# A change to a kernel

A Trainium2 kernel in Tile. Each change is traced through the code before it is run; then its result is given, and at the end why.

## The inputs

From the reference program:

~~~python
D_MODEL = 1024
BATCH = 1
SEQ = 512
DEPTH = 1
CHUNK = 64
PLE_DIM = 256
BRANCH_WIDTH = D_MODEL // 2
N_BRANCH = 4
SG_BLOCK = 128
SG_GROUPS = 4
SG_WIDTH = BRANCH_WIDTH
GLA_HEADS = 4
GLA_DK = 64
GLA_DV = BRANCH_WIDTH // GLA_HEADS
GLA_RANK = 16
GLA_TAU = 16.0
ATT_HEADS = 8
ATT_HD = BRANCH_WIDTH // ATT_HEADS
ATT_BAND = 9
MAX_REL = 256
REL_TABLE = CHUNK + MAX_REL
CONV_WIDTH = BRANCH_WIDTH
CONV_K = 31
D_FF = 4 * D_MODEL
EPS = 1e-6
NEG_INF = -1e30
IN_SPLITS = (SG_WIDTH, SG_WIDTH,
             GLA_HEADS * GLA_DK, GLA_HEADS * GLA_DK, GLA_HEADS * GLA_DV, GLA_HEADS * GLA_DV, GLA_RANK,
             ATT_HEADS * ATT_HD, ATT_HEADS * ATT_HD, ATT_HEADS * ATT_HD,
             CONV_WIDTH, CONV_WIDTH)
IN_COLS = 2 * SG_WIDTH + 2 * GLA_HEADS * GLA_DK + 2 * GLA_HEADS * GLA_DV + GLA_RANK + 3 * ATT_HEADS * ATT_HD + 2 * CONV_WIDTH
kernel_name = "hybrid_gated_branch_streaming_encoder"
_drawn_inputs = setup_inputs
def setup_inputs(seed: int = 0) -> dict:
    key = jax.random.key(seed)
    ks = iter(jax.random.split(key, 40))
    def nrm(shape, scale):
        return scale * jax.random.normal(next(ks), shape, jnp.float32)
    def gain(shape):
        return 1.0 + nrm(shape, 0.05)
    L = DEPTH
    return {
        "x": nrm((BATCH, SEQ, D_MODEL), 1.0),
        "p": nrm((DEPTH, BATCH, SEQ, PLE_DIM), 1.0),
        "norm1_g": gain((L, D_MODEL)),
        "w_in": nrm((L, D_MODEL, IN_COLS), D_MODEL ** -0.5),
        "sg_ln_g": gain((L, SG_WIDTH)),
        "sg_ln_b": nrm((L, SG_WIDTH), 0.02),
        "sg_w": nrm((L, SG_GROUPS, SG_BLOCK, SG_BLOCK), SG_BLOCK ** -0.5),
        "sg_b": 1.0 + nrm((L, SG_GROUPS, SG_BLOCK), 0.1),
        "gla_w_a2": nrm((L, GLA_RANK, GLA_HEADS * GLA_DK), GLA_RANK ** -0.5),
        "gla_b_a": nrm((L, GLA_HEADS * GLA_DK), 0.1),
        "gla_norm_g": gain((L, GLA_HEADS * GLA_DV)),
        "att_rel_bias": nrm((L, ATT_HEADS, REL_TABLE), 0.5),
        "conv_dw_w": nrm((L, CONV_K, CONV_WIDTH), CONV_K ** -0.5),
        "conv_dw_b": nrm((L, CONV_WIDTH), 0.02),
        "conv_ln_g": gain((L, CONV_WIDTH)),
        "conv_ln_b": nrm((L, CONV_WIDTH), 0.02),
        "w_branch": nrm((L, N_BRANCH, BRANCH_WIDTH, D_MODEL), BRANCH_WIDTH ** -0.5),
        "w_gate": nrm((L, N_BRANCH, D_MODEL, D_MODEL), D_MODEL ** -0.5),
        "b_gate": nrm((L, N_BRANCH, D_MODEL), 0.02),
        "w_out": nrm((L, D_MODEL, D_MODEL), D_MODEL ** -0.5),
        "norm2_g": gain((L, D_MODEL)),
        "w_ff1": nrm((L, D_MODEL, D_FF), D_MODEL ** -0.5),
        "w_ff2": nrm((L, D_FF, D_MODEL), D_FF ** -0.5),
        "norm3_g": gain((L, D_MODEL)),
        "w_ple_gate": nrm((L, D_MODEL, D_MODEL), D_MODEL ** -0.5),
        "b_ple_gate": nrm((L, D_MODEL), 0.02),
        "w_ple": nrm((L, PLE_DIM, D_MODEL), PLE_DIM ** -0.5),
        "final_g": gain((D_MODEL,)),
    }
def setup_inputs(seed=0):
    import zlib
    import numpy as np
    out = dict(_drawn_inputs(seed))
    spreads = {}
    factors = {'sg_ln_g': 4.318,
     'sg_ln_b': 21.851,
     'gla_b_a': 4.424,
     'gla_norm_g': 3.877,
     'conv_dw_b': 4.948,
     'conv_ln_g': 3.456,
     'conv_ln_b': 8.0,
     'b_gate': 8.0,
     'norm3_g': 36.272,
     'b_ple_gate': 200.0,
     'sg_b': 3.862,
     'att_rel_bias': 4.308}
    for name, (base, spread) in spreads.items():
        noise = np.random.default_rng([zlib.crc32(name.encode()), seed]).standard_normal(out[name].shape)
        drawn = base * np.exp(spread * noise) if base else spread * noise
        out[name] = __import__('jax').numpy.asarray(drawn.astype(out[name].dtype))
    for name, factor in factors.items():
        out[name] = (out[name] * factor).astype(out[name].dtype)
    return out
~~~

## The kernel

This version passes the check below.

~~~python
from contextlib import ExitStack
import concourse.bass as bass
import concourse.tile as tile
from concourse import mybir
F32 = mybir.dt.float32
F32R = mybir.dt.float32r
I32 = mybir.dt.int32
AF = mybir.ActivationFunctionType
OP = mybir.AluOpType
PSUM = bass.MemoryType.PSUM
S = 512
D = 1024
BW = 512
EPS = 1e-6
NKD = D // 128
NKB = BW // 128
DFF = 4096
CONV_K = 31
SPLITS = (512, 512, 256, 256, 512, 512, 16, 512, 512, 512, 512, 512)
NAMES = ("sg_u", "sg_v", "g_q", "g_k", "g_v", "g_r", "g_a", "a_q", "a_k", "a_v", "c_a", "c_g")
COL = {}
_o = 0
for _n, _w in zip(NAMES, SPLITS):
    COL[_n] = _o
    _o += _w
VEC = {}
_o = 0
for _n, _w in (("n1", 8), ("n2", 8), ("n3", 8), ("dwb", 4), ("glag", 4), ("clg", 4), ("clb", 4),
               ("bg", 32), ("dww", 4 * CONV_K)):
    VEC[_n] = _o
    _o += _w
NVEC = _o
HALF0 = VEC["glag"]
W_SLOTS = 5
LEAD = 3
RAW = 4
FILL = 0.8
WARM = 4
U_SLOTS = 55
def layout():
    out = []
    tok = lambda n: [("tok", "w_in", COL[n], 512, (2 * i, 2 * i + 1), 1024) for i in range(4)]
    ch = lambda n, m: ("ch", "w_in", COL[n] + 128 * m, 1024)
    out += tok("a_v")
    out += [("gka", i, 816 if i < 2 else 544) for i in range(3)]
    out += tok("g_v")
    for m in range(4):
        out += [ch("a_q", m), ch("a_k", m)]
    for m in range(4):
        out += [ch("c_g", m), ch("c_a", m)]
    out += [ch("g_q", m) for m in range(2)]
    out += [ch("g_r", m) for m in range(4)]
    def branch(n):
        for m in range(8):
            out.append(("gate", n, m, 1024))
            if m % 2 == 0:
                out.append(("br", n, m // 2, 1024))
    branch(2)
    out += tok("sg_v")
    out += [ch("sg_u", m) for m in range(4)]
    branch(1)
    branch(0)
    branch(3)
    out += [("ch", "w_out", 128 * m, 1024) for m in range(8)]
    for g in range(4):
        out += [("ch", "w_ff1", 1024 * g + 128 * m, 1024) for m in range(8)]
        out += [("ff2", g, m, 1024) for m in range(8)]
    for half in range(2):
        out.append(("tok", "w_ple", 512 * half, 512, (0, 1), 1024))
    for half in range(2):
        out += [("tok", "w_ple_gate", 512 * half, 512, (2 * i, 2 * i + 1), 1024) for i in range(4)]
    return out
PIECES = layout()
def build(tc, x, w, vec, wa2, sgw, rows, rb, pt, out):
    nc = tc.nc
    PE, ACT, DVE, POOL = nc.tensor, nc.scalar, nc.vector, nc.gpsimd
    ctx = ExitStack()
    pool = ctx.enter_context(tc.tile_pool(name="sb", bufs=1))
    ppool = ctx.enter_context(tc.tile_pool(name="ps", bufs=1, space=PSUM))
    ctx.enter_context(tc.manual_schedule())
    cnt = [0]
    cost = {"pe": 0.0, "dve": 0.0}
    def name(p):
        cnt[0] += 1
        return f"{p}{cnt[0]}"
    def U(dt=F32, shape=(128, 512)):
        return pool.tile(list(shape), dt, tag="u", bufs=U_SLOTS, name=name("u"))
    def bank():
        return ppool.tile([128, 512], F32, tag="bank", bufs=8, name=name("b"))
    def small(n):
        return pool.tile([128, n], F32, tag=f"s{n}", bufs=8, name=name("s"))
    def size(ap):
        n = 1
        for d in ap.shape[1:]:
            n *= d
        return n
    def tt(o, a, b, op):
        cost["dve"] += 60 + 1.05 * size(o)
        return DVE.tensor_tensor(o, a, b, op=op)
    def stt(o, a, s, b, op0, op1):
        cost["dve"] += 80 + 1.05 * size(o)
        return DVE.scalar_tensor_tensor(o, a, s, b, op0=op0, op1=op1)
    def ts(o, a, s1, s2, op0, op1=None):
        cost["dve"] += 60 + 0.55 * size(o)
        if op1 is None:
            return DVE.tensor_scalar(o, a, s1, None, op0=op0)
        return DVE.tensor_scalar(o, a, s1, s2, op0=op0, op1=op1)
    def copy(o, a, **k):
        return ACT.activation(o, a, AF.Copy, **k)
    def mm(o, l, r, start, stop):
        n = max(size(r), 256)
        cost["pe"] += n / 2.4 * (1 if r.dtype == F32R else 4)
        PE.matmul(o, l, r, start=start, stop=stop)
    def transpose(o, i):
        cost["pe"] += 110
        PE.transpose(o, i, ident)
    def split(src, scale=None, ps=None):
        hi, lo = U(F32R), U(F32R)
        copy(hi, src)
        tt(lo, src, hi.bitcast(F32), OP.subtract)
        return hi, lo
    def splits(srcs):
        his, los = [U(F32R) for _ in srcs], [U(F32R) for _ in srcs]
        for hi, src in zip(his, srcs):
            copy(hi, src)
        for hi, lo, src in zip(his, los, srcs):
            tt(lo, src, hi.bitcast(F32), OP.subtract)
        return list(zip(his, los))
    def col(n, i):
        return vecs[:, VEC[n] + i:VEC[n] + i + 1]
    ident = pool.tile([128, 128], F32, name="ident")
    later = pool.tile([128, 128], F32, name="later")
    jp = pool.tile([128, 128], I32, name="jp")
    mean = pool.tile([128, 128], F32, name="mean")
    ind = pool.tile([128, 2], F32, name="ind")
    ones = pool.tile([128, 1], F32, name="ones")
    mhalf = pool.tile([128, 16], F32, name="mhalf")
    vecs = pool.tile([128, NVEC], F32, name="vecs")
    warm = U()
    raws, parts = {}, {}
    state = {"dma": 0, "split": 0}
    def load_piece():
        j = state["dma"]
        if j >= len(PIECES):
            return
        n = PIECES[j][-1]
        t = pool.tile([128, 1024], F32, tag="raw", bufs=RAW, name=name("raw"))
        for a, b in ((0, 512), (512, n)) if j == 0 else ((0, n),):
            nc.sync.dma_start(t[:, a:b], w[j, :, a:b])
        raws[j] = t
        state["dma"] += 1
    def split_piece(between=None):
        j = state["split"]
        n = PIECES[j][-1]
        t = raws.pop(j)
        hi = pool.tile([128, 1024], F32R, tag="wh", bufs=W_SLOTS, name=name("wh"))
        lo = pool.tile([128, 1024], F32R, tag="wl", bufs=W_SLOTS, name=name("wl"))
        cuts = ((0, 512), (512, n)) if j == 0 else ((0, n),)
        for a, b in cuts:
            if between is not None:
                between()
            copy(hi[:, a:b], t[:, a:b])
            tt(lo[:, a:b], t[:, a:b], hi[:, a:b].bitcast(F32), OP.subtract)
        parts[j] = (hi, lo)
        state["split"] += 1
        load_piece()
    def prefetch(last, lead, most=2):
        k = 0
        while state["split"] < len(PIECES) and state["split"] <= last + lead:
            if state["split"] > last and k >= most:
                break
            split_piece()
            k += 1
    side = []
    filler = []
    def advance(point="start"):
        for e in list(side):
            if e[2] != point:
                continue
            if e[1] > 0:
                e[1] -= 1
                continue
            try:
                r = next(e[0])
                e[1:] = (0, r) if isinstance(r, str) else (r or 0, "start")
            except StopIteration:
                side.remove(e)
    def start(g, wait=0, first=False):
        side.insert(0 if first else len(side), [g, wait, "start"])
    def fill():
        while filler and cost["dve"] < FILL * cost["pe"]:
            try:
                next(filler[0])
            except StopIteration:
                filler.pop(0)
    now = [None]
    def middle():
        prefetch(*now[0])
        advance("mid")
    def step(last, mms, evac, own=True, lead=LEAD):
        prefetch(last, 0)
        now[0] = (last, lead)
        advance()
        b = bank() if own else None
        mms(b)
        fill()
        if evac is not None:
            evac(b)
        return b
    def tok_steps(key, pieces, xs, nw, after, counts=None, lead=LEAD, every=None):
        bs = [bank() for _ in range(4)]
        k0 = 0
        for i in range(pieces):
            n = counts[i] if counts else 2
            def mms(_, i=i, n=n, k0=k0):
                for k in range(n):
                    if k == n // 2:
                        middle()
                    for tb in range(4):
                        tok_mm(bs[tb][:, :nw], base[key] + i, k, tb, xs[k0 + k], nw, k0 + k == 0, k0 + k == NKD - 1)
            step(base[key] + i, mms, None, own=False, lead=lead)
            k0 += n
        if every:
            return every(bs)
        for tb in range(4):
            after(tb, bs[tb])
    def ch_mm(b, j, xs, c0=0, width=128):
        hi, lo = parts[j]
        n = len(xs)
        sl = lambda t, k: t[:, k * width + c0:k * width + c0 + 128]
        seq = []
        for k in range(n - 1):
            seq += [(hi, k, 0), (hi, k, 1)]
        seq += [(lo, k, 0) for k in range(n - 1)]
        seq += [(hi, n - 1, 0), (hi, n - 1, 1), (lo, n - 1, 0)]
        for i, (t, k, q) in enumerate(seq):
            if i == len(seq) // 2:
                middle()
            mm(b, sl(t, k), xs[k][q], i == 0, i == len(seq) - 1)
    def tok_mm(o, j, i, tb, xk, nw, first, last, c0=0, cn=None):
        hi, lo = parts[j]
        c = slice(i * nw + c0, i * nw + c0 + (cn or nw))
        t = slice(tb * 128, tb * 128 + 128)
        mm(o, xk[0][:, t], hi[:, c], first, False)
        mm(o, xk[0][:, t], lo[:, c], False, False)
        mm(o, xk[1][:, t], hi[:, c], False, last)
    def power(ms, n):
        r = small(n)
        POOL.tensor_tensor(r, ms, mhalf[:, :n], op=OP.pow)
        return r
    def token_stats(b, ss, n=4, c0=0):
        for tb in range(4):
            mm(b[:, c0 + tb:c0 + tb + 1], ss[:, tb * 128:tb * 128 + 128], ones, True, True)
    def spread(r, c0=0):
        b = bank()
        for tb in range(4):
            transpose(b[:, tb * 128:tb * 128 + 128], r[:, c0 + tb:c0 + tb + 1].to_broadcast([128, 128]))
        return b
    def row(i):
        t = U()
        nc.sync.dma_start(t, bass.AP(tensor=rows.tensor, offset=rows.offset + i * 512, ap=[[0, 128], [1, 512]]))
        return t
    POOL.iota(jp, pattern=[[1, 128]], base=0, channel_multiplier=-1)
    DVE.memset(warm, 0.0)
    ACT.activation(ones, warm[:, 0:1], AF.Exp)
    DVE.memset(ones, 1.0)
    xs_raw = []
    def load_x():
        t = U()
        nc.sync.dma_start(t, x[len(xs_raw)])
        xs_raw.append(t)
    load_x()
    nc.sync.dma_start(vecs, vec)
    load_piece()
    load_x()
    load_x()
    load_piece()
    load_x()
    load_x()
    load_piece()
    load_x()
    load_x()
    load_x()
    load_piece()
    b = bank()
    for i in range(WARM):
        PE.matmul(b[:, 0:256], warm[:, 0:128], warm[:, 0:256], start=True, stop=True)
    DVE.tensor_scalar(ident, jp, 0.0, None, op0=OP.is_equal)
    DVE.memset(mhalf, -0.5)
    base = {}
    j = 0
    for key, n in (("a_v", 4), ("gka", 3), ("g_v", 4), ("qk", 8), ("conv", 8), ("g_q", 2), ("g_r", 4), ("br2", 12),
                   ("sg_v", 4), ("sg_u", 4), ("br1", 12), ("br0", 12), ("br3", 12), ("w_out", 8), ("ff", 64),
                   ("up", 2), ("ple0", 4), ("ple1", 4)):
        base[key] = j
        j += n
    assert j == len(PIECES)
    ss = None
    xg = []
    vb = [bank() for _ in range(4)]
    xn = []
    st = {}
    for k in range(NKD):
        def scaled(k=k):
            hi, lo = U(F32R), U(F32R)
            copy(hi, xs_raw[k], scale=col("n1", k))
            stt(lo, xs_raw[k], col("n1", k), hi.bitcast(F32), OP.mult, OP.subtract)
            xg.append((hi, lo))
        if k == 0:
            scaled()
        if k % 2 == 0 or k > 4:
            split_piece(scaled if k > 4 else None)
        if k and k <= 4 or k > 4 and len(xg) == k:
            scaled()
        sq = U()
        ACT.activation(sq, xs_raw[k], AF.Square)
        if ss is None:
            ss = sq
        else:
            n_ = U()
            POOL.tensor_tensor(n_, ss, sq, op=OP.add)
            ss = n_
        if k == NKD - 1:
            b = bank()
            token_stats(b, ss)
            ms = small(4)
            ts(ms, b[:, 0:4], 1.0 / D, EPS, OP.mult, OP.add)
            r1 = power(ms, 4)
        for tb in range(4):
            tok_mm(vb[tb], k // 2, k % 2, tb, xg[k], 512, k == 0, k == NKD - 1)
        if k == NKD - 2:
            DVE.memset(ind, 0.0)
            DVE.memset(ind[0:64, 0:1], 1.0 / 16)
            DVE.memset(ind[64:128, 1:2], 1.0 / 16)
            DVE.memset(mean, 1.0 / BW)
            DVE.tensor_scalar(later, jp, 0.0, 1.0 / 16, op0=OP.is_lt, op1=OP.mult)
            DVE.memset(later[64:128, 0:64], 0.0)
            ts(vecs[:, HALF0:], vecs[:, HALF0:], 0.5, None, OP.mult)
    av = []
    for tb in range(4):
        av.append([])
        for i in range(2):
            t = U(F32R)
            v = t.rearrange("p (h q d) -> p h q d", h=4, q=2)
            src = vb[tb][:, i * 256:i * 256 + 256].rearrange("p (h d) -> p h d", h=4)
            copy(v[:, :, 0], src, scale=r1[:, tb:tb + 1])
            stt(v[:, :, 1], src, r1[:, tb:tb + 1], v[:, :, 0].bitcast(F32), OP.mult, OP.subtract)
            av[tb].append(t)
    def normalise():
        b = spread(r1)
        r1b = U()
        copy(r1b, b)
        yield
        for k in range(0, NKD, 2):
            ts_ = [U(), U()]
            for i in range(2):
                stt(ts_[i], xs_raw[k + i], col("n1", k + i), r1b, OP.mult, OP.mult)
            xn.extend(splits(ts_))
            yield
    wa2t = pool.tile([33, 256], F32, name="wa2t")
    nc.sync.dma_start(wa2t, wa2)
    pads = []
    gk, gv, gq, gs, yb = [], [], [], [], [None] * 4
    alr = pool.tile([128, 64], F32, name="alr")
    def gla():
        b = bank()
        for tb in range(4):
            transpose(b[0:16, tb * 128:tb * 128 + 128], alr[:, tb * 16:tb * 16 + 16])
        at = U()
        POOL.memset(at[0:32], 0.0)
        copy(at[0:16], b[0:16])
        POOL.memset(at[32:33], 1.0)
        yield
        la = []
        for i in range(2):
            z = bank()
            for q in range(2):
                tb = 2 * i + q
                mm(z[:, q * 256:q * 256 + 256], at[0:33, tb * 128:tb * 128 + 128], wa2t, True, True)
            la.append(z)
        es = []
        for i in range(2):
            e = U()
            ACT.activation(e, la[i], AF.Abs)
            es.append(e)
        for e in es:
            ACT.activation(e, e, AF.Exp, scale=-1.0)
        for i in range(2):
            ACT.activation(es[i], es[i], AF.Ln, bias=1.0)
            stt(es[i], la[i], 0.0, es[i], OP.min, OP.subtract)
        la = es
        yield 1
        kd = []
        tot = bank()
        for i in range(2):
            b = bank()
            mm(b, later, la[i], True, True)
            e = U()
            ACT.activation(e, b, AF.Exp)
            tt(e, e, gk[i], OP.mult)
            kd.append(e)
        for tb in range(4):
            for pr in range(2):
                c = pr * 8 + tb * 2
                mm(tot[:, c:c + 2], la[tb // 2][:, (tb % 2) * 256 + pr * 128:(tb % 2) * 256 + pr * 128 + 128],
                   ind, True, True)
        dec = small(16)
        ACT.activation(dec, tot[:, 0:16], AF.Exp)
        yield 1
        while not pads:
            yield
        sts = []
        for c in range(8):
            tb, r0 = c // 2, 64 * (c % 2)
            b = bank()
            s = U()
            qq = [slice(pr * 256, pr * 256 + 256) for pr in range(2)]
            for pr, q in enumerate(qq):
                mm(b[:, q], kd[tb // 2][r0:r0 + 64, (tb % 2) * 256 + pr * 128:(tb % 2) * 256 + pr * 128 + 128],
                   gv[tb][r0:r0 + 64, q], True, True)
            for pr, q in enumerate(qq):
                if c:
                    stt(s[:, q], sts[-1][:, q], dec[:, pr * 8 + c:pr * 8 + c + 1], b[:, q], OP.mult, OP.add)
                else:
                    copy(s[:, q], b[:, q])
            sts.append(s)
            if c % 2:
                yield
        while len(gs) < 4:
            yield
        sqs, ys = [], []
        for h in range(4):
            pr, r0 = h // 2, 64 * (h % 2)
            o = bank()
            for c in range(8):
                mm(o[:, c * 64:c * 64 + 64], sts[c][r0:r0 + 64, pr * 256 + (h % 2) * 128:pr * 256 + (h % 2) * 128 + 128],
                   gq[pr][r0:r0 + 64, c * 64:c * 64 + 64], True, True)
            q, y = U(), U()
            ACT.activation(q, o, AF.Square)
            stt(y, o, col("glag", h), gs[h], OP.mult, OP.mult)
            sqs.append(q)
            ys.append(y)
            yield
        b = bank()
        for h in range(4):
            token_stats(b, sqs[h], c0=4 * h)
        ms = small(16)
        ts(ms, b[:, 0:16], 1.0 / 128, EPS, OP.mult, OP.add)
        r = power(ms, 16)
        yield 1
        for h in range(4):
            b = spread(r, 4 * h)
            tt(ys[h], ys[h], b, OP.mult)
            yb[h] = split(ys[h])
            if h % 2:
                yield
    start(normalise(), 0)
    def after(tb, b):
        if tb % 2 == 0:
            gk.append(U())
        copy(gk[-1][:, (tb % 2) * 256:(tb % 2) * 256 + 256], b[:, 0:256], scale=r1[:, tb:tb + 1])
        copy(alr[:, tb * 16:tb * 16 + 16], b[:, 256:272], scale=r1[:, tb:tb + 1])
    tok_steps("gka", 3, xg, 272, after, (3, 3, 2))
    start(gla(), 1, True)
    def after(tb, b):
        t = U()
        copy(t, b, scale=r1[:, tb:tb + 1])
        gv.append(t)
    tok_steps("g_v", 4, xg, 512, after)
    xg = xs_raw = None
    qs, ks_, ysum, yc = {}, {}, {}, [None] * 4
    order = (3, 2, 0, 1)
    at_q = {3: (0, 0), 2: (1, 0), 0: (1, 384), 1: (2, 0)}
    at_k = {0: (0, 0), 1: (1, 0), 3: (1, 384), 2: (2, 0)}
    def rel_load(h):
        m = U()
        nc.sync.dma_start(m, bass.AP(tensor=rb.tensor, offset=rb.offset + h * 639, ap=[[1, 128], [1, 512]]))
        rels[h] = m
    rels = {}
    for h in range(2):
        rel_load(h)
    def stacked(b, scale):
        t = pool.tile([128, 2, 512], F32R, tag="stack", bufs=6, name=name("stack"))
        for i in range(2):
            copy(t[0:64, i], b[64 * i:64 * i + 64], scale=scale)
        for i in range(2):
            stt(t[64:128, i], b[64 * i:64 * i + 64], scale, t[0:64, i].bitcast(F32), OP.mult, OP.subtract)
        return t
    def swapped(s):
        t = pool.tile([128, 2, 512], F32R, tag="stack", bufs=6, name=name("stack"))
        POOL.dma_start(t[0:64], s[64:128])
        POOL.dma_start(t[64:128], s[0:64])
        return t
    def head(h):
        hp, r0 = divmod(h, 2)
        r0 *= 64
        if h < 6:
            rel_load(h + 2)
        yield "mid"
        rel = rels.pop(h)
        POOL.memset(rel[0:64, 0:64], -1e30)
        q1, q2, k1 = (t[:, h % 2] for t in (*qs[hp], ks_[hp]))
        p = [U() for _ in range(3)]
        mx, nmx, sm, rc = small(4), small(4), small(4), small(4)
        sc = [bank() for _ in range(3)]
        def rows_of(t, b_):
            i, c = at_q[b_]
            return t[i][:, c:c + 128 * (b_ + 1)]
        for b_ in order:
            o = rows_of(sc, b_)
            n = 128 * (b_ + 1)
            tq = slice(b_ * 128, b_ * 128 + 128)
            mm(o, q1[:, tq], k1[:, 0:n], True, False)
            mm(o, q2[:, tq], k1[:, 0:n], False, True)
        for b_ in order:
            n = 128 * (b_ + 1)
            cost["dve"] += 80 + 1.05 * n
            DVE.tensor_tensor_reduce(out=rows_of(p, b_), in0=rows_of(sc, b_), in1=rel[:, 0:n][:, ::-1],
                                     scale=1.0, scalar=-3e38, op0=OP.add, op1=OP.max,
                                     accum_out=mx[:, b_:b_ + 1])
        ts(nmx, mx, -1.0, None, OP.mult)
        yield
        for b_ in order:
            pb = rows_of(p, b_)
            ACT.activation(pb, pb, AF.Exp, bias=nmx[:, b_:b_ + 1], accum_out=sm[:, b_:b_ + 1])
        yield "mid"
        DVE.reciprocal(rc, sm)
        for b_ in order:
            pb = rows_of(p, b_)
            ts(pb, pb, rc[:, b_:b_ + 1], None, OP.mult)
        yield
        tp = [bank() for _ in range(3)]
        for jb in (0, 1, 3, 2):
            i, c = at_k[jb]
            for b_ in range(jb, 4):
                transpose(tp[i][:, c + (b_ - jb) * 128:c + (b_ - jb) * 128 + 128],
                          rows_of(p, b_)[:, jb * 128:jb * 128 + 128])
        th, tl = [], []
        for i, n in ((0, 512), (1, 512), (2, 256)):
            hi, lo = U(F32R), U(F32R)
            copy(hi[:, :n], tp[i][:, :n])
            tt(lo[:, :n], tp[i][:, :n], hi[:, :n].bitcast(F32), OP.subtract)
            th.append(hi)
            tl.append(lo)
        yield
        o = bank()
        for jb in range(4):
            i, c = at_k[jb]
            n = 512 - 128 * jb
            v = av[jb][h // 4][:, (h % 4) * 128:(h % 4) * 128 + 128]
            dst = o[:, 128 * jb:512]
            mm(dst, v, th[i][:, c:c + n], jb == 0, False)
            mm(dst, v, tl[i][:, c:c + n], False, jb == 3)
        other = U()
        copy(other[r0:r0 + 64], o[64 - r0:128 - r0])
        if h % 2 == 0:
            ysum[hp] = U()
        y = ysum[hp]
        tt(y[r0:r0 + 64], o[r0:r0 + 64], other[r0:r0 + 64], OP.add)
        if h % 2:
            yc[hp] = split(y)
    j = base["qk"]
    for hp in range(4):
        def evac_q(b, hp=hp):
            t = stacked(b, 0.125)
            qs[hp] = (t, swapped(t))
        def evac_k(b, hp=hp):
            ks_[hp] = stacked(b, 1.0)
            start(head(2 * hp), 0)
            start(head(2 * hp + 1), 1)
        step(j, lambda b, j=j: ch_mm(b, j, xn), evac_q)
        step(j + 1, lambda b, j=j: ch_mm(b, j + 1, xn), evac_k)
        j += 2
    acc = [None] * 4
    yd = []
    def taps():
        for t in range(CONV_K):
            for m in range(4):
                src = pads[m][:, t:t + 512]
                wc = vecs[:, VEC["dww"] + m * CONV_K + t:VEC["dww"] + m * CONV_K + t + 1]
                if t == 0:
                    acc[m] = U()
                    ts(acc[m], src, wc, col("dwb", m), OP.mult, OP.add)
                else:
                    stt(acc[m], src, wc, acc[m], OP.mult, OP.add)
                yield
        start(conv_norm(), 0)
    def conv_norm():
        s01, s23, s = U(), U(), U()
        tt(s01, acc[0], acc[1], OP.add)
        tt(s23, acc[2], acc[3], OP.add)
        tt(s, s01, s23, OP.add)
        yield 1
        b = bank()
        mm(b, mean, s, True, True)
        for m in range(4):
            tt(acc[m], acc[m], b, OP.subtract)
        sq = []
        for m in range(4):
            q = U()
            ACT.activation(q, acc[m], AF.Square)
            sq.append(q)
        s01, s23, s = U(), U(), U()
        tt(s01, sq[0], sq[1], OP.add)
        tt(s23, sq[2], sq[3], OP.add)
        tt(s, s01, s23, OP.add)
        yield 1
        b = bank()
        token_stats(b, s)
        ms = small(4)
        ts(ms, b[:, 0:4], 1.0 / BW, EPS, OP.mult, OP.add)
        r = power(ms, 4)
        yield 1
        b = spread(r)
        rbc = U()
        copy(rbc, b)
        yield
        for m in range(4):
            z, th = U(), U()
            tt(z, acc[m], rbc, OP.mult)
            ts(z, z, col("clg", m), col("clb", m), OP.mult, OP.add)
            ACT.activation(th, z, AF.Tanh)
            y = U()
            stt(y, th, 1.0, z, OP.add, OP.mult)
            yd.append(split(y))
            if m % 2:
                yield
    j = base["conv"]
    for m in range(4):
        hold = {}
        def evac_g(b, hold=hold):
            t = U()
            ACT.activation(t, b, AF.Tanh, scale=0.5)
            hold["t"] = t
        def evac_a(b, hold=hold, m=m):
            t = pool.tile([128, 544], F32, name=f"pad{m}")
            DVE.memset(t[:, 0:CONV_K - 1], 0.0)
            stt(t[:, CONV_K - 1:CONV_K - 1 + 512], hold["t"], 1.0, b, OP.add, OP.mult)
            pads.append(t)
            if m == 3:
                filler.append(taps())
                cost["pe"] = cost["dve"] = 0.0
        step(j, lambda b, j=j: ch_mm(b, j, xn), evac_g)
        step(j + 1, lambda b, j=j: ch_mm(b, j + 1, xn), evac_a)
        j += 2
    for m in range(2):
        def evac(b):
            t = U()
            copy(t, b, scale=0.125)
            gq.append(t)
        j = base["g_q"] + m
        step(j, lambda b, j=j: ch_mm(b, j, xn), evac)
    for m in range(4):
        def evac(b):
            t = U()
            ACT.activation(t, b, AF.Tanh, scale=0.5)
            stt(t, t, 1.0, b, OP.add, OP.mult)
            gs.append(t)
        j = base["g_r"] + m
        step(j, lambda b, j=j: ch_mm(b, j, xn), evac)
    merged = [None] * 8
    def branch(n, key, ready, ys, last=False):
        while side and not ready():
            advance()
            advance("mid")
        j = base[key]
        for m in range(8):
            gj = j + (m // 2) * 3 + (0 if m % 2 == 0 else 2)
            bj = j + (m // 2) * 3 + 1
            gb = step(max(gj, bj), lambda b, gj=gj: ch_mm(b, gj, xn), None)
            def evac(b, m=m, gb=gb):
                th = U()
                ACT.activation(th, gb, AF.Tanh, scale=0.5, bias=col("bg", n * 8 + m))
                if merged[m] is None:
                    merged[m] = U()
                    stt(merged[m], th, 1.0, b, OP.add, OP.mult)
                else:
                    stt(th, th, 1.0, b, OP.add, OP.mult)
                    tt(merged[m], merged[m], th, OP.add)
                if last:
                    hi, lo = U(F32R), U(F32R)
                    copy(hi, merged[m], scale=0.5)
                    stt(lo, merged[m], 0.5, hi.bitcast(F32), OP.mult, OP.subtract)
                    merged[m] = (hi, lo)
            step(max(gj, bj), lambda b, bj=bj, m=m: ch_mm(b, bj, ys, c0=(m % 2) * 128, width=256), evac)
    branch(2, "br2", lambda: yc[3] is not None, yc)
    rowt = [row(i) for i in range(3)]
    sgt = pool.tile([128, 4, 128], F32, name="sgt")
    nc.sync.dma_start(sgt, sgw)
    POOL.memset(sgt[64:128, :, 0:64], 0.0)
    vn, su, ya = [], [], []
    def sg_norm(tb, t):
        bs, ag, sh = small(6), small(2), small(1)
        DVE.bn_stats(bs, t)
        DVE.bn_aggr(ag, bs)
        ts(sh, ag[:, 1:2], EPS, None, OP.add)
        r = power(sh, 1)
        yield
        ts(t, t, ag[:, 0:1], r, OP.subtract, OP.mult)
        POOL.tensor_tensor(t, t, rowt[0], op=OP.mult)
        POOL.tensor_tensor(t, t, rowt[1], op=OP.add)
    def sg_mix():
        yield
        for g in range(4):
            b = bank()
            for tb in range(4):
                mm(b[:, tb * 128:tb * 128 + 128], vn[tb][:, g * 128:g * 128 + 128], sgt[:, g, :], True, True)
            t = U()
            tt(t.rearrange("p (n i) -> p n i", n=4), b.rearrange("p (n i) -> p n i", n=4),
               rowt[2][:, None, g * 128:g * 128 + 128].to_broadcast([128, 4, 128]), OP.add)
            tt(t, t, su[g], OP.mult)
            ya.append(split(t))
            if g % 2:
                yield
    def after(tb, b):
        t = U()
        ACT.activation(t, b, AF.Gelu_apprx_tanh)
        vn.append(t)
        start(sg_norm(tb, t), 0)
    tok_steps("sg_v", 4, xn, 512, after)
    for m in range(4):
        def evac(b, m=m):
            t = U()
            ACT.activation(t, b, AF.Gelu_apprx_tanh)
            su.append(t)
            if m == 3:
                start(sg_mix(), 0)
        j = base["sg_u"] + m
        step(j, lambda b, j=j: ch_mm(b, j, xn), evac)
    branch(1, "br1", lambda: yb[3] is not None, yb)
    branch(0, "br0", lambda: len(ya) == 4, ya)
    xr = []
    def load_residual():
        for m in range(8):
            t = U()
            nc.sync.dma_start(t, x[m])
            xr.append(t)
            yield
    start(load_residual(), 4)
    branch(3, "br3", lambda: len(yd) == 4, yd, last=True)
    hs, hg = [], []
    ssq = {"s": None}
    def add_square(t):
        q = U()
        ACT.activation(q, t, AF.Square)
        if ssq["s"] is None:
            ssq["s"] = q
        else:
            tt(ssq["s"], ssq["s"], q, OP.add)
    def scaled_split(t, g):
        hi, lo = U(F32R), U(F32R)
        copy(hi, t, scale=g)
        stt(lo, t, g, hi.bitcast(F32), OP.mult, OP.subtract)
        return hi, lo
    for m in range(8):
        def evac(b, m=m):
            h = xr[m]
            tt(h, h, b, OP.add)
            hg.append(scaled_split(h, col("n2", m)))
            hs.append(h)
            add_square(h)
        j = base["w_out"] + m
        step(j, lambda b, j=j: ch_mm(b, j, merged), evac)
    rn = {}
    def norm_stats(key, wide):
        b = bank()
        token_stats(b, ssq["s"])
        ms = small(4)
        ts(ms, b[:, 0:4], 1.0 / D, EPS, OP.mult, OP.add)
        r = power(ms, 4)
        ssq["s"] = None
        if not wide:
            rn[key] = r
            return
        yield
        b = spread(r)
        t = U()
        copy(t, b)
        rn[key] = t
    start(norm_stats("n2", True), 1)
    held = []
    def ff_evac(b, ff):
        if "n2" not in rn:
            held.append(b)
            return
        while held:
            ff_one(held.pop(0), ff)
        ff_one(b, ff)
    def ff_one(b, ff):
        a, q = U(), U()
        stt(a, b, 0.0, rn["n2"], OP.max, OP.mult)
        ACT.activation(q, a, AF.Square)
        ff.append(split(q))
    ht = {}
    sums = {}
    def to_tokens(tb, half):
        b = bank()
        for k in range(4):
            transpose(b[:, k * 128:k * 128 + 128], hs[half * 4 + k][:, tb * 128:tb * 128 + 128])
        t = U()
        copy(t, b)
        ht[tb, half] = t
    def first_half():
        for tb in range(4):
            to_tokens(tb, 0)
            yield
    hg3 = []
    ptt, rowp = [], []
    def load_last():
        ts_ = []
        for k in range(2):
            t = U()
            nc.sync.dma_start(t, pt[k])
            ts_.append(t)
        rowp.extend(row(3 + i) for i in range(4))
        yield 1
        for t in ts_:
            ptt.append(split(t))
            yield
    for g in range(4):
        ff = []
        for m in range(8):
            j = base["ff"] + 16 * g + m
            step(j, lambda b, j=j: ch_mm(b, j, hg), lambda b: ff_evac(b, ff))
        if g == 3:
            hg = None
            start(load_last())
        for m in range(8):
            if g == 3 and m == 4:
                start(first_half(), 1)
            def evac(b, m=m):
                tt(hs[m], hs[m], b, OP.add)
                if g == 3:
                    hg3.append(scaled_split(hs[m], col("n3", m)))
                    add_square(hs[m])
            j = base["ff"] + 16 * g + 8 + m
            step(j, lambda b, j=j: ch_mm(b, j, ff), evac)
    start(norm_stats("n3", False), 1)
    ups = {}
    def up(tb, half, pj):
        u = bank()
        for k in range(2):
            tok_mm(u, pj, k, tb, ptt[k], 512, k == 0, k == 1)
        if half == 0:
            t = U()
            copy(t, u)
            u = t
        ups[tb, half] = u
    def gated(half, bs, c=slice(0, 512)):
        n = c.stop - c.start
        zs = {}
        for tb, b in bs:
            z = zs[tb] = U()[:, :n]
            stt(z, b[:, c], rn["n3"][:, tb:tb + 1], rowp[half][:, c], OP.mult, OP.add)
        for tb, _ in bs:
            ACT.activation(zs[tb], zs[tb], AF.Tanh, scale=0.5)
        for tb, _ in bs:
            stt(zs[tb], zs[tb], 1.0, ups[tb, half][:, c], OP.add, OP.mult)
        for tb, _ in bs:
            h = ht[tb, half][:, c]
            stt(h, zs[tb], 0.5, h, OP.mult, OP.add)
            a, e = small(1), small(1)
            q = U()[:, :n]
            ACT.activation(q, h, AF.Square, accum_out=a)
            ts(e, a, 1.0 / D, sums.get(tb, EPS), OP.mult, OP.add)
            sums[tb] = e
        for tb, _ in bs:
            h = ht[tb, half][:, c]
            tt(h, h, rowp[2 + half][:, c], OP.mult)
    def write(tb):
        rf = power(sums[tb], 1)
        for i in range(2):
            o = ht[tb, i]
            if i:
                ts(o, o, rf, None, OP.mult)
            else:
                copy(o, o, scale=rf)
            nc.sync.dma_start(out[0, tb * 128:tb * 128 + 128, i * 512:i * 512 + 512], o)
    def before():
        for tb in range(4):
            up(tb, 0, base["up"])
            yield
    start(before(), 0)
    tok_steps("ple0", 4, hg3, 512, None, lead=4, every=lambda bs: gated(0, list(enumerate(bs))))
    for tb in range(4):
        def mms(b, tb=tb):
            up(tb, 1, base["up"] + 1)
            to_tokens(tb, 1)
            for k in range(NKD):
                tok_mm(b, base["ple1"] + k // 2, k % 2, tb, hg3[k], 512, k == 0, k == NKD - 1)
        def evac(b, tb=tb):
            gated(1, [(tb, b)])
            if tb:
                write(tb - 1)
        if tb < 3:
            step(base["ple1"] + 3, mms, evac)
    up(3, 1, base["up"] + 1)
    to_tokens(3, 1)
    for c in (0, 256):
        b = bank()
        for k in range(NKD):
            tok_mm(b[:, c:c + 256], base["ple1"] + k // 2, k % 2, 3, hg3[k], 512, k == 0, k == NKD - 1, c, 256)
        gated(1, [(3, b)], slice(c, c + 256))
        if c == 0:
            write(2)
    write(3)
    ctx.close()
def kernel(**inputs):
    import numpy as np
    import concourse.bacc as bacc
    from concourse.bass_utils import run_bass_kernel_spmd
    a = {k: np.asarray(v) for k, v in inputs.items()}
    w_in = a["w_in"][0]
    mats = {"w_in": w_in, "w_out": a["w_out"][0], "w_ff1": a["w_ff1"][0], "w_ple": a["w_ple"][0],
            "w_ple_gate": a["w_ple_gate"][0]}
    def parts_first(m):
        return m.reshape(-1, 128, m.shape[1]).transpose(1, 0, 2)
    wp = np.zeros((len(PIECES), 128, 1024), np.float32)
    gka = parts_first(np.concatenate([w_in[:, COL["g_k"]:COL["g_k"] + 256], w_in[:, COL["g_a"]:COL["g_a"] + 16]], 1))
    for j, e in enumerate(PIECES):
        if e[0] == "tok":
            _, m, c, n, ks, _ = e
            t = parts_first(mats[m][:, c:c + n])[:, ks[0]:ks[-1] + 1]
        elif e[0] == "ch":
            _, m, c, _ = e
            t = parts_first(mats[m][:, c:c + 128])
        elif e[0] == "gka":
            t = gka[:, 3 * e[1]:3 * e[1] + 3]
        elif e[0] == "gate":
            t = parts_first(a["w_gate"][0, e[1]][:, e[2] * 128:e[2] * 128 + 128])
        elif e[0] == "br":
            t = parts_first(a["w_branch"][0, e[1]][:, e[2] * 256:e[2] * 256 + 256])
        else:
            t = parts_first(a["w_ff2"][0][e[1] * 1024:e[1] * 1024 + 1024, e[2] * 128:e[2] * 128 + 128])
        t = t.reshape(128, -1)
        wp[j, :, :t.shape[1]] = t
    cols = lambda v: v.reshape(-1, 128).T
    vec = np.concatenate([cols(a["norm1_g"][0]), cols(a["norm2_g"][0]), cols(a["norm3_g"][0]),
                          cols(a["conv_dw_b"][0]), cols(a["gla_norm_g"][0]), cols(a["conv_ln_g"][0]),
                          cols(a["conv_ln_b"][0]), cols(a["b_gate"][0]),
                          a["conv_dw_w"][0].T.reshape(4, 128, CONV_K).transpose(1, 0, 2).reshape(128, -1)], 1)
    wa2 = np.zeros((33, 256), np.float32)
    wa2[:16] = a["gla_w_a2"][0]
    wa2[32] = a["gla_b_a"][0]
    arrays = {
        "x": a["x"][0].T.reshape(8, 128, S),
        "w": wp,
        "vec": vec,
        "wa2": wa2,
        "sgw": a["sg_w"][0].transpose(2, 0, 1),
        "rows": np.concatenate([a["sg_ln_g"][0], a["sg_ln_b"][0], a["sg_b"][0].reshape(-1), a["b_ple_gate"][0],
                                a["final_g"]]).reshape(7, 512),
        "rb": np.pad(a["att_rel_bias"][0], ((0, 0), (64, 255)), mode="edge"),
        "pt": a["p"][0, 0].T.reshape(2, 128, S),
    }
    arrays = {k: np.ascontiguousarray(v) for k, v in arrays.items()}
    nc = bacc.Bacc("TRN2", target_bir_lowering=False, num_devices=1)
    args = [nc.dram_tensor(k, v.shape, F32, kind="ExternalInput").ap() for k, v in arrays.items()]
    args.append(nc.dram_tensor("out", (1, S, D), F32, kind="ExternalOutput").ap())
    with tile.TileContext(nc) as tc:
        build(tc, *args)
    r = run_bass_kernel_spmd(nc, [arrays], core_ids=[0])
    return r.results[0]["out"]
~~~

## The check

Each version is built for the chip and then run in the instruction-level simulator with its race detector on. The run must end, and the outputs must be finite and agree with the reference within bounds. A version can fail by a data race, a semaphore race, a deadlock, NaN or inf, wrong values, a read of memory that it has not written, or a refusal by the build. The simulator fills memory that was never written with NaN and refuses most reads of bytes that still belong to an earlier tile. Tile gives a tile its slot at its first write; tiles of one tag take their slots in the order in which the code first writes them, while other ready work may be reordered; a deadlock over slots is found when the kernel is built.

## Change 1, to the kernel above

~~~diff
--- before.py
+++ after.py
@@ -195,8 +195,8 @@
                 filler.pop(0)
     now = [None]
     def middle():
+        advance("mid")
         prefetch(*now[0])
-        advance("mid")
     def step(last, mms, evac, own=True, lead=LEAD):
         prefetch(last, 0)
         now[0] = (last, lead)
@@ -428,30 +428,34 @@
                 yield
         while len(gs) < 4:
             yield
-        sqs, ys = [], []
+        on = []
+        for tb in range(4):
+            o = bank()
+            for c in (2 * tb, 2 * tb + 1):
+                for h in range(4):
+                    pr, r0 = h // 2, 64 * (h % 2)
+                    mm(o[64 * (c % 2):64 * (c % 2) + 64, h * 128:h * 128 + 128],
+                       gq[pr][r0:r0 + 64, c * 64:c * 64 + 64],
+                       sts[c][r0:r0 + 64, pr * 256 + (h % 2) * 128:pr * 256 + (h % 2) * 128 + 128], True, True)
+            q, t = U(), U()
+            ms = small(4)
+            ACT.activation(q, o, AF.Square)
+            cost["dve"] += 600
+            DVE.tensor_reduce(ms, q.rearrange("p (h e) -> p h e", h=4), axis=mybir.AxisListType.X, op=OP.add)
+            ts(ms, ms, 1.0 / 128, EPS, OP.mult, OP.add)
+            r = power(ms, 4)
+            tt(t.rearrange("p (h e) -> p h e", h=4), o.rearrange("p (h e) -> p h e", h=4),
+               r[:, :, None].to_broadcast([128, 4, 128]), OP.mult)
+            on.append(t)
+            yield
+        yield
         for h in range(4):
-            pr, r0 = h // 2, 64 * (h % 2)
-            o = bank()
-            for c in range(8):
-                mm(o[:, c * 64:c * 64 + 64], sts[c][r0:r0 + 64, pr * 256 + (h % 2) * 128:pr * 256 + (h % 2) * 128 + 128],
-                   gq[pr][r0:r0 + 64, c * 64:c * 64 + 64], True, True)
-            q, y = U(), U()
-            ACT.activation(q, o, AF.Square)
-            stt(y, o, col("glag", h), gs[h], OP.mult, OP.mult)
-            sqs.append(q)
-            ys.append(y)
-            yield
-        b = bank()
-        for h in range(4):
-            token_stats(b, sqs[h], c0=4 * h)
-        ms = small(16)
-        ts(ms, b[:, 0:16], 1.0 / 128, EPS, OP.mult, OP.add)
-        r = power(ms, 16)
-        yield 1
-        for h in range(4):
-            b = spread(r, 4 * h)
-            tt(ys[h], ys[h], b, OP.mult)
-            yb[h] = split(ys[h])
+            b = bank()
+            for tb in range(4):
+                transpose(b[:, tb * 128:tb * 128 + 128], on[tb][:, h * 128:h * 128 + 128])
+            y = U()
+            stt(y, b, col("glag", h), gs[h], OP.mult, OP.mult)
+            yb[h] = split(y)
             if h % 2:
                 yield
     start(normalise(), 0)
@@ -854,6 +858,9 @@
             stt(z, b[:, c], rn["n3"][:, tb:tb + 1], rowp[half][:, c], OP.mult, OP.add)
         for tb, _ in bs:
             ACT.activation(zs[tb], zs[tb], AF.Tanh, scale=0.5)
+        if half and c.start == 0:
+            for tb, _ in bs:
+                tt(ht[tb, 0], ht[tb, 0], rowp[2], OP.mult)
         for tb, _ in bs:
             stt(zs[tb], zs[tb], 1.0, ups[tb, half][:, c], OP.add, OP.mult)
         for tb, _ in bs:
@@ -862,11 +869,10 @@
             a, e = small(1), small(1)
             q = U()[:, :n]
             ACT.activation(q, h, AF.Square, accum_out=a)
+            if half:
+                tt(h, h, rowp[3][:, c], OP.mult)
             ts(e, a, 1.0 / D, sums.get(tb, EPS), OP.mult, OP.add)
             sums[tb] = e
-        for tb, _ in bs:
-            h = ht[tb, half][:, c]
-            tt(h, h, rowp[2 + half][:, c], OP.mult)
     def write(tb):
         rf = power(sums[tb], 1)
         for i in range(2):
~~~

### Trace

1. Hunks.
- `middle()`: `advance("mid")` now runs before `prefetch`; touches tags raw, wh, wl and the "mid" phases of `head`.
- `gla` output: token-major `o` bank per `tb`, eight matmuls each, operands `gq` and `sts` exchanged; new `tensor_reduce`, `small(4)`, `on` tiles in tag u; then transposes into a bank per head, `y`, `split`.
- `gated`: multiply of `ht[tb, 0]` by `rowp[2]` moved to the half 1 call with `c.start == 0`.
- `gated`: multiply by `rowp[3]` moved behind the Square; trailing loop removed.

2. `middle()`. Does a "mid" phase need a piece split by that prefetch? The "mid" phases of `head` are the memset, score matmuls and reduce, and later the reciprocal and scaling. They read `qs`, `ks_`, `rels`, never `parts`. `prefetch(last, 0)` at the top of `step` supplies the piece in use. Allocation order inside tags u and bank is unchanged, since `split_piece` uses only raw, wh and wl. Closed.

3. Shapes of the new matmul. lhsT is `gq[pr][r0:r0 + 64, c * 64:c * 64 + 64]`: K = 64 key channels, M = 64 tokens. rhs is `sts[c][r0:r0 + 64, ...128 columns]`: K = 64, N = 128. Output is [64, 128] at partition `64 * (c % 2)`. Both operands start at `r0`, both fp32. Head h takes channels `pr*128 + r0` and state columns `pr*256 + (h%2)*128`: h=0 gives 0, h=1 128, h=2 256, h=3 384, the same blocks as the removed code. The product is o[token, dv] = sum over dk of q times state, the transpose of the old one. Values are right.

4. Tile positions, by hand for tb=0. The Trainium skill, "TensorE: Matmul & The Clock Gate", says the row of the tile position follows the operands' SBUF start partition and the column follows the output's PSUM start partition.
- c=0, h=0: row 0, output partitions 0-63, columns 0-127.
- c=0, h=1: row 64, partitions 0-63, columns 128-255.
- c=0, h=2: row 0, partitions 0-63, columns 256-383.
- c=0, h=3: row 64, partitions 0-63, columns 384-511.
- c=1, h=0..3: the same alternation of rows 0, 64, 0, 64 on partitions 64-127.
For tb=3, c=6 and 7 follow the same pattern. All eight writes go to the one tile `o = bank()`, 512 fp32 = one 2 KiB bank.

5. Are consecutive writes from different row tiles into that bank ordered? h=0 (row tile 0) and h=1 (row tile 64) are adjacent on the PE queue and both write quadrants 0 and 1 of the same bank, at disjoint columns. The same page says matmuls on distinct row groups run concurrently, starting a few nanoseconds apart; in-order start and end does not prevent overlap. The Trainium skill, "PSUM — Partial Sum Buffer", says different row tiles cannot access one bank at the same time, software must synchronise them, and two such writes of one tiling mode into one bank × quadrant raise the collision error. It also says a different address in the same bank × quadrant still collides. Tile gives two TensorE instructions queue order only, which does not suffice across row tiles of one tiling mode in one bank × quadrant; safety comes from a separate PSUM tile per row tile, or from explicit synchronisation between them. Between h=0 and h=1 there is no `bank()`, no other engine's instruction and no data dependency, since the output columns are disjoint and the inputs are only read. This is a PSUM bank conflict, on every `tb`.

6. How did the removed block avoid it? There `o = bank()` sat inside `for h`, so `r0` was fixed for all eight writes to a bank. The state loop likewise fixes `r0 = 64 * (c % 2)` per `b = bank()`. The guard was the loop structure, and it went with the hunk.

7. Written-bits. Every new matmul has `True, True`. Each start clears bits over the bank on its quadrants but leaves data, and nothing accumulates. The eight writes cover 128 partitions × 512 columns, so `ACT.activation(q, o, AF.Square)` reads no unwritten byte.

8. Norm. `tensor_reduce` on VectorE reads `q` in SBUF as [128, 4, 128] and writes `ms` [128, 4], fp32. The mean over 128 plus EPS, power -0.5 on GpSimd with SBUF operands only, gives r[token, head]. `tt(t, o, r broadcast)` has one PSUM tensor input. The ScalarE read and VectorE read of `o` are chained through `q`, `ms` and `r`, so they cannot overlap. VectorE neighbours `ts(ms, ms...)` after the reduce are a read-after-write that Tile guards with a semaphore.

9. Bank lifetime. `o` is fully read before `yield`, and `b` in the head loop is read by `stt` directly after its four transposes. No bank is held across a yield. The transposes take full 128-partition inputs, one row tile. `b[dv, tb*128 + token]` matches the channel-major `gs[h]` and the column `col("glag", h)`, which is pre-halved as before.

10. Tag u. The old block held `sqs` and `ys` (8 tiles) across yields; the new one holds 4 `on` tiles, with `q` freed at once. Resumptions: old 4, then 1 with a wait of 1, then 2; new 4, one bare yield, then 2. The block finishes about one step earlier, inside branch 2 where `ch_mm` needs `xn` and `yc`. Live count is no higher against 55 slots. Tag s4 has 8 slots: `ms` and `r` are consumed in the same phase. No slot cycle appears in the printed lines.

11. `gated`, half 0. The Square of `ht[tb, 0]` is taken unscaled in the half 0 call. The scaling by `rowp[2]` happens once per tb: tb=0,1,2 with default `slice(0, 512)`, tb=3 only at `c = 0`, not at 256. `write(tb - 1)` follows `gated(1, tb-1)` of the previous step; `write(2)` and `write(3)` follow theirs. Each half-0 tile is scaled before its write.

12. `gated`, half 1. `tt(h, h, rowp[3][:, c])` is traced after the Square reads `h`, a write-after-read that Tile orders. For tb=3 the slices 0:256 and 256:512 are each scaled once. `rowp[2]` lives longer, up to the last calls, as `rowp[3]` already did; one more u slot at a point with `xn`, `hg` and `merged` released.

13. Weighing. The arithmetic of all hunks matches the earlier version, operands are legal, and no unwritten read or slot deadlock shows. The one fault is step 5: alternating row tiles 0 and 64 writing the same bank × quadrants back to back with queue order alone. It is met at the first `tb` of the new `gla` output block and does not depend on the schedule. The forecast is failure as a PSUM bank conflict, a data race.

Verdict before the run: it fails with a data race (chance of passing: 10 in 100).

### Result

The version failed with a data race.

~~~text
PsumBankConflict: PSUM bank conflict (core 0): PE WRITE(b473_2165) and the earlier PE WRITE(b473_2165) both use PSUM bank 1, partitions 0-31, and nothing orders them: the earlier instruction is PE instruction #1071 and engine PE is only synchronized with PE instructions through #974. PSUM collision: two Tensor Engine matmuls from different row tiles (stationary operands at SBUF partitions 0 and 64, tiling mode 64x64) write the same PSUM bank quadrant (partitions 0-63 and 0-63) without ordering. The PE array runs different row tiles of one tiling mode concurrently; on trn2 this is NRT error 1004 (PSUM_COLLISION) at 4 or more fp32 columns per matmul and silently wrong sums at 1-2 columns.
Prior Instruction I-2166 :  PE Matmult out=[dt.float32@b473_2165_set:[[512, 64], [1, 128]]] in=[dt.float32@u368_1579_set:[[512, 64], [1, 128]], dt.float32@u447_1973_set:[[512, 64], [1, 64]]] start_tensor_calc=True stop_tensor_calc=True tile_size=(64, 64) tile_position=(0, 0) 
Current Instruction I-2167 :  PE Matmult out=[dt.float32@b473_2165_set+128:[[512, 64], [1, 128]]] in=[dt.float32@u368_1579_set+32896:[[512, 64], [1, 128]], dt.float32@u447_1973_set+32768:[[512, 64], [1, 64]]] start_tensor_calc=True stop_tensor_calc=True tile_size=(64, 64) tile_position=(64, 0) 
~~~

## Trying a fix

Step 5 found it. I-2166 and I-2167 are head 0 at tile position (0, 0) and head 1 at (64, 0), both writing b473_2165, bank 1, at columns 0 and 128. Each row tile needs its own bank: even and odd heads must separate, while the evacuation stays token-major.

~~~diff
--- before.py
+++ after.py
@@ -431,20 +431,23 @@
         on = []
         for tb in range(4):
-            o = bank()
+            o = [bank(), bank()]
             for c in (2 * tb, 2 * tb + 1):
                 for h in range(4):
                     pr, r0 = h // 2, 64 * (h % 2)
-                    mm(o[64 * (c % 2):64 * (c % 2) + 64, h * 128:h * 128 + 128],
+                    mm(o[h % 2][64 * (c % 2):64 * (c % 2) + 64, pr * 128:pr * 128 + 128],
                        gq[pr][r0:r0 + 64, c * 64:c * 64 + 64],
                        sts[c][r0:r0 + 64, pr * 256 + (h % 2) * 128:pr * 256 + (h % 2) * 128 + 128], True, True)
             q, t = U(), U()
             ms = small(4)
-            ACT.activation(q, o, AF.Square)
+            for i in range(2):
+                ACT.activation(q[:, i * 256:i * 256 + 256], o[i][:, 0:256], AF.Square)
             cost["dve"] += 600
             DVE.tensor_reduce(ms, q.rearrange("p (h e) -> p h e", h=4), axis=mybir.AxisListType.X, op=OP.add)
             ts(ms, ms, 1.0 / 128, EPS, OP.mult, OP.add)
             r = power(ms, 4)
-            tt(t.rearrange("p (h e) -> p h e", h=4), o.rearrange("p (h e) -> p h e", h=4),
-               r[:, :, None].to_broadcast([128, 4, 128]), OP.mult)
+            for i in range(2):
+                tt(t[:, i * 256:i * 256 + 256].rearrange("p (h e) -> p h e", h=2),
+                   o[i][:, 0:256].rearrange("p (h e) -> p h e", h=2),
+                   r[:, 2 * i:2 * i + 2, None].to_broadcast([128, 2, 128]), OP.mult)
             on.append(t)
             yield
@@ -453,5 +456,6 @@
             b = bank()
             for tb in range(4):
-                transpose(b[:, tb * 128:tb * 128 + 128], on[tb][:, h * 128:h * 128 + 128])
+                c0 = (h % 2) * 256 + (h // 2) * 128
+                transpose(b[:, tb * 128:tb * 128 + 128], on[tb][:, c0:c0 + 128])
             y = U()
             stt(y, b, col("glag", h), gs[h], OP.mult, OP.mult)
~~~

Heads 0 and 2 use row tile 0 in one bank, heads 1 and 3 row tile 64 in another, so no bank sees both before evacuation. Columns of `q`, `r` and `t` run in head order 0, 2, 1, 3, and `c0` maps the transposes back. The phase takes two banks, beside one waiting gate bank at most, out of eight. A remaining risk is the sliced broadcast or a fault that the race hid; both look small. Chance of passing: 88 in 100.

The patched version passed the check.

The run confirms the patched version on the simulator, not on a chip. It cures the fault: row tiles 0 and 64 now write separate banks, and the token-major output stays. It gives up a second bank per `tb`, half of each unused. "must separate" is too strong: explicit ordering between the two row tiles in one bank would also do. The `middle()` and `gated` hunks passed along with it, untested alone.

## Why change 1 failed

The Trainium skill, "PSUM — Partial Sum Buffer", gives the rule: different row tiles may not use one bank at once, and software must keep them apart. At 128 columns per matmul a chip would raise error 1004, so the harm is real.

The original block was protected by `o = bank()` inside `for h`, which fixed `r0` per bank. In the new block, the two values of `c % 2` in one bank are column tiles on disjoint partitions, which that page allows.

The trace in hindsight. Step 5 decided it, on the tile positions of step 4, and both hold. Step 6 named the lost guard correctly. Step 10 left out `gs`, which the new block reads only in its second head loop: there `on` and `gs` begin as eight tiles where the old block had four `ys`, so "no higher" holds for the block's peak but not at that point. Steps 8 and 12 rested on Tile's semaphores, which the kernel does not print. The trace named no second fault, and the run of the patched version showed none. That version keeps the `middle()` and `gated` edits and the bare `yield`, which supports steps 2, 11 and 12, in the simulator only, and step 10 in that the build found no slot deadlock.

To carry over. When a change renests loops around matmuls with K below 128, list the operands' start partition for every write into each PSUM tile. Writes from different row tiles of one tiling mode into one bank quadrant need separate banks or quadrants, or explicit ordering, even at disjoint columns.
